# A change to a kernel

A Trainium2 kernel in raw Bass. Each change is traced through the code before it is run; then its result is given, and at the end why.

## The inputs

From the reference program:

~~~python
D_MODEL = 1024
BATCH = 1
SEQ = 256
DEPTH = 1
HEAD_DIM = 64
SCALE = HEAD_DIM ** -0.5
NSA_HEADS = 8
NSA_GROUPS = 2
NSA_HPG = NSA_HEADS // NSA_GROUPS
CMP_LEN = 32
CMP_STRIDE = 16
CMP_HIDDEN = 128
SEL_BLOCK = 64
SEL_TOPN = 8
WINDOW = 256
WIN_QBLOCK = 128
MOBA_HEADS = 4
MOBA_BLOCK = 256
MOBA_TOPK = 3
MEM_LEN = 256
MEM_HEADS = 4
GATHER_QCHUNK = 32
N_BRANCHES = 3
D_FF = -(-8 * D_MODEL // (3 * 256)) * 256
REL_BUCKETS = 32
REL_MAX_DIST = 128
N_BIAS_HEADS = NSA_HEADS + MOBA_HEADS
RMS_EPS = 1e-6
NEG_INF = -1e30
FORCE_SCORE = 1e4
NSA_Q_W = NSA_HEADS * HEAD_DIM
NSA_KV_W = NSA_GROUPS * HEAD_DIM
NSA_GATE_W = NSA_HEADS * 3
MOBA_W = MOBA_HEADS * HEAD_DIM
MEM_W = MEM_HEADS * HEAD_DIM
SPLIT_SIZES = (NSA_Q_W,) + (NSA_KV_W,) * 6 + (NSA_GATE_W,) + (MOBA_W,) * 3 + (MEM_W,) + (D_MODEL,) * N_BRANCHES
IN_WIDTH = sum(SPLIT_SIZES)
kernel_name = 'hybrid_nsa_moba_memory_block'
_drawn_inputs = setup_inputs
def setup_inputs(seed: int = 0) -> dict:
    key = jax.random.key(seed)
    ks = jax.random.split(key, 24)
    def nrm(k, shape, scale):
        return jax.random.normal(k, shape, jnp.float32) * scale
    def gain(k):
        return 1.0 + 0.05 * jax.random.normal(k, (DEPTH, D_MODEL), jnp.float32)
    return {
        'x': nrm(ks[0], (BATCH, SEQ, D_MODEL), 1.0),
        'mem': nrm(ks[1], (BATCH, MEM_LEN, D_MODEL), 1.0),
        'rel_bias': nrm(ks[2], (REL_BUCKETS, N_BIAS_HEADS), 0.1),
        'pre_mix_g': gain(ks[3]),
        'mem_norm_g': gain(ks[4]),
        'post_mix_g': gain(ks[5]),
        'w_in': nrm(ks[6], (DEPTH, D_MODEL, IN_WIDTH), D_MODEL ** -0.5),
        'cmp_pos_k': nrm(ks[7], (DEPTH, CMP_LEN, HEAD_DIM), 0.02),
        'cmp_w1_k': nrm(ks[8], (DEPTH, CMP_LEN * HEAD_DIM, CMP_HIDDEN), (CMP_LEN * HEAD_DIM) ** -0.5),
        'cmp_w2_k': nrm(ks[9], (DEPTH, CMP_HIDDEN, HEAD_DIM), CMP_HIDDEN ** -0.5),
        'cmp_pos_v': nrm(ks[10], (DEPTH, CMP_LEN, HEAD_DIM), 0.02),
        'cmp_w1_v': nrm(ks[11], (DEPTH, CMP_LEN * HEAD_DIM, CMP_HIDDEN), (CMP_LEN * HEAD_DIM) ** -0.5),
        'cmp_w2_v': nrm(ks[12], (DEPTH, CMP_HIDDEN, HEAD_DIM), CMP_HIDDEN ** -0.5),
        'w_mem_kv': nrm(ks[13], (DEPTH, D_MODEL, 2 * MEM_W), D_MODEL ** -0.5),
        'w_nsa_o': nrm(ks[14], (DEPTH, NSA_Q_W, D_MODEL), NSA_Q_W ** -0.5),
        'w_moba_o': nrm(ks[15], (DEPTH, MOBA_W, D_MODEL), MOBA_W ** -0.5),
        'w_mem_o': nrm(ks[16], (DEPTH, MEM_W, D_MODEL), MEM_W ** -0.5),
        'w_mix_out': nrm(ks[17], (DEPTH, D_MODEL, D_MODEL), D_MODEL ** -0.5),
        'pre_ffn_g': gain(ks[18]),
        'post_ffn_g': gain(ks[19]),
        'w_ffn_gate': nrm(ks[20], (DEPTH, D_MODEL, D_FF), D_MODEL ** -0.5),
        'w_ffn_up': nrm(ks[21], (DEPTH, D_MODEL, D_FF), D_MODEL ** -0.5),
        'w_ffn_down': nrm(ks[22], (DEPTH, D_FF, D_MODEL), D_FF ** -0.5),
    }
def setup_inputs(seed=0):
    import zlib
    import numpy as np
    out = dict(_drawn_inputs(seed))
    spreads = {}
    factors = {'mem_norm_g': 2.885, 'cmp_pos_k': 64.0, 'cmp_pos_v': 14.984, 'rel_bias': 3.505}
    for name, (base, spread) in spreads.items():
        noise = np.random.default_rng([zlib.crc32(name.encode()), seed]).standard_normal(out[name].shape)
        drawn = base * np.exp(spread * noise) if base else spread * noise
        out[name] = __import__('jax').numpy.asarray(drawn.astype(out[name].dtype))
    for name, factor in factors.items():
        out[name] = (out[name] * factor).astype(out[name].dtype)
    return out
~~~

## The kernel

This version passes the check below. Parts that the changes do not touch are left out, as marked.

~~~python
from contextlib import ExitStack
import concourse.bass as bass
from concourse import mybir
F32 = mybir.dt.float32
F32R = mybir.dt.float32r
ALU = mybir.AluOpType
ACT = mybir.ActivationFunctionType
AX = mybir.AxisListType.X
P = 128
SEQ = 256
TILES = SEQ // P
D = 1024
KD = D // P
HD = 64
SCALE = HD ** -0.5
NSA_H, GROUPS, HPG = 8, 2, 4
# ... lines 17 to 23 left out
KF = D_FF // P
# ... lines 25 to 29 left out
SLICE = 512
ATT_TAIL = ATT_W - 4 * SLICE
RAW, SUBS = 4, 4
AHEAD = SUBS - 1
B_ATT, B_MEMKV, B_TAIL, B_GATE, B_MOBA, B_MEM, B_GATE_NSA, B_NSA, B_MIX, B_GU, B_DOWN = 0, 4, 5, 6, 10, 12, 14, 16, 18, 20, 31
GU_BLOCKS, GU_W = 11, 256
U_GU, U_DOWN = 32, 54
UNITS = U_DOWN + 2 * KF // 4
V_GATE, V_MOBA, V_MEM, V_GATE_NSA, V_NSA, V_MIX, V_GU, V_DOWN = 24, 40, 42, 44, 52, 56, 2 * U_GU, 2 * U_DOWN
# ... lines 39 to 41 left out
QK_BATCHES = [("compress", 0), ("q", Q_NSA), ("q", Q_NSA + 2), ("k", K_SEL), ("q", Q_MOBA), ("k", K_MOBA), ("k", K_MEM), ("q", Q_MEM)]
QK_COMPRESS, QK_LAST = 0, 7
G_W, MASK_W = 384, 127
G_ROOM = 64
# ... lines 46 to 56 left out
                jobs.append((kind, h, Q_NSA + i, keys, h))
    return jobs
def ends_group(job):
    return job % 4 == 3
# ... lines 61 to 66 stand in the diff
    jobs = job_plan()
    xf = a["x"][0].rearrange("(t p) d -> p t d", p=P)
    memf = a["mem"][0].rearrange("(t p) d -> p t d", p=P)
    gxt, memt = a["gx"], a["memt"].rearrange("(k p) n -> p k n", p=P)
# ... lines 71 to 76 left out
    with ExitStack() as ctx:
        def sb(name, shape, dt=F32, stack=ctx):
            return stack.enter_context(nc.sbuf_tensor(name, shape, dt))
        def psum(name, shape):
            return ctx.enter_context(nc.psum_tensor(name, shape, F32))
        def sem(name):
            return ctx.enter_context(nc.semaphore(name))
# ... lines 84 to 95 stand in the diff
        eps = sb("eps", [P, 1])
        ssq = sb("ssq", [P, 8, TILES])
        part = sb("part", [P, 2, 2, TILES])
        rstd = sb("rstd", [P, 8, TILES])
        small = sb("small", [P, 48])
        with ExitStack() as s:
            memh = sb("memh", [P, KD, SEQ], F32R, s)
            with ExitStack() as early:
                memt0 = sb("memt0", [P, KD, SEQ], F32, early)
            meml = sb("meml", [P, KD, SEQ], F32R, s)
# ... lines 106 to 111 left out
        late = ExitStack()
# ... lines 113 to 147 left out
            jst = sb("jst", [P, 5, JOBS, TILES], F32, s)
        with late:
            ah = sb("ah", [P, KF, SEQ], F32R, late)
# ... lines 151 to 158 stand in the diff
        sbank = psum("sbank", [P, 2, 512])
        ptb = psum("ptb", [P, 512])
        ob = psum("ob", [P, 512])
        quad = [sbank[:, 0], sbank[:, 1], ptb[:], ob[:]]
        loaded = [sem(f"loaded{i}") for i in range(RAW)]
        hi_done = sem("hi_done")
        lo_done = sem("lo_done")
        mm_done = sem("mm_done")
        acc0_done = sem("acc0_done")
        ev = [sem("ev0"), sem("ev1")]
        xd, xsd, memd, memtd = sem("xd"), sem("xsd"), sem("memd"), sem("memtd")
        xtd = [sem(f"xtd{i}") for i in range(5)]
        constd = sem("constd")
        sub0d, sub2d = [sem(f"sub0d{i}") for i in range(2)], sem("sub2d")
        posd, biasd, cmpd, gpostd = sem("posd"), sem("biasd"), sem("cmpd"), sem("gpostd")
        grow_done, g_stored, tb_d = sem("grow_done"), sem("g_stored"), sem("tb_d")
        out_d = sem("out_d")
        zeroed = sem("zeroed")
        dve_c = sem("dve_c")
        ssq_done, root_done, rstd_done = sem("ssq_done"), sem("root_done"), sem("rstd_done")
        tp_done, th_done, tl_done = sem("tp_done"), sem("th_done"), sem("tl_done")
        eps_set, bias_row = sem("eps_set"), sem("bias_row")
        xh_done, xl_done, memh_done, meml_done = sem("xh_done"), sem("xl_done"), sem("memh_done"), sem("meml_done")
        tbc_done = sem("tbc_done")
        qk_pe, qk_ev = sem("qk_pe"), [sem("qk_ev0"), sem("qk_ev1")]
        cmp_pos, cmp_g, cmp_pe, cmp_dve, cmp_act = sem("cmp_pos"), sem("cmp_g"), sem("cmp_pe"), sem("cmp_dve"), sem("cmp_act")
        s_done, x_done, e_done, r_done, p_done = (sem("s_done"), sem("x_done"), sem("e_done"), sem("r_done"),
                                                  sem("p_done"))
        t_done, te_done, pv_done = sem("t_done"), sem("te_done"), sem("pv_done")
        oh_done, ol_done = sem("oh_done"), sem("ol_done")
# ... lines 189 to 197 stand in the diff
            return c - SLICE if c >= SLICE else 3 * SLICE + c
        def prob_cols(kind, t):
            if kind == "mem":
                return 256 * t, 256 * t + 256
            return (0, 128) if t == 0 else (128, 384)
        def turned_pairs(beta):
            kind, first = QK_BATCHES[beta]
            return (qt if kind == "q" else kt)[:, first:first + 2, :]
        def qk_bank(beta):
            bank = ob[:] if beta == QK_LAST else sbank[:, beta % 2]
            return bank.rearrange("p (a n) -> p a n", a=2)
        def compress_bank(kv):
            return (sbank[:, 0], ptb[:])[kv][:, 0:SEQ]
# ... lines 211 to 213 left out
        def half_rows(side):
            return slice(HD * side, HD * side + HD)
        def pair_queries(dst, src):
            return (dst.rearrange("p (i g d) -> p g i d", g=GROUPS, i=HPG),
# ... lines 218 to 242 stand in the diff
                else:
                    load.then_inc(loaded[1], 32)
            plain(2, w_in, 0, SLICE)
            plain(3, w_in, 4, SLICE)
            sp.dma_start(x0[:], xf).then_inc(xd, 16)
            def projection(b):
                w, c, width = (w_memkv, 0, SLICE) if b == B_MEMKV else \
                    (w_in, SLICE * min(b, B_MEMKV), ATT_TAIL if b == B_TAIL else SLICE)
                for half in range(2):
                    plain(2 * b + half, w, 4 * half, c, width)
            projection(2)
            sp.wait_ge(grow_done, 2)
            sp.dma_start(g_scratch, grow[:]).then_inc(g_stored, 16)
            sp.dma_start(memt0[:], memt).then_inc(memtd, 16)
            projection(3)
            sp.dma_start(mems[:], memf).then_inc(memd, 16)
            projection(B_MEMKV)
            sp.wait_ge(g_stored, 16)
            sp.dma_start(tb[:], bass.AP(g_scratch.tensor, 0, [[1, P], [G_W, BIAS_H], [1, SEQ]])).then_inc(tb_d, 16)
            projection(B_TAIL)
            u = 2 * B_GATE
            for gate_blocks, weights in (((2, 3, 4, 5), (w_moba, w_mem)), ((0, 1), ())):
# ... lines 265 to 268 left out
                for w in weights:
                    unit(u, u % RAW, [(raw[:, u % RAW, 2 * n:2 * n + 2, :], w[:, :, SLICE * n:SLICE * n + SLICE])
# ... lines 271 to 275 left out
            for n in range(2):
                for half in range(2):
                    plain(u, w_mix, 4 * half, SLICE * n)
                    u += 1
            def gate_up(i, j):
                for half in range(2):
                    u, slot = U_GU + 2 * i + half, (2 * j + half) % RAW
# ... lines 283 to 292 stand in the diff
                for c in (0, 2):
                    n, k = divmod(4 * j + c, KF)
                    cut.append((raw[:, u % RAW, c:c + 2, :], w_down[:, k:k + 2, SLICE * n:SLICE * n + SLICE]))
                unit(u, u % RAW, cut)
            for t in range(TILES):
                for n in range(2):
                    c = slice(SLICE * n, SLICE * n + SLICE)
                    sp.wait_ge(fin_done[n], t + 1)
                    sp.dma_start(outf[:, t, c], xs[:, t, c]).then_inc(out_d, 16)
            sp.wait_ge(out_d, 16 * 4)
        @block.gpsimd
        def _(pool):
# ... lines 305 to 313 left out
            pool.wait_ge(mm_done, 4)
# ... lines 315 to 323 left out
            for t, seen in ((0, 7), (1, NCMP)):
                src = tb[:, 0:NSA_H, 96 + P * t:97 + P * t]
# ... lines 326 to 330 left out
            for n, (kind, *_r) in enumerate(jobs):
                pool.wait_ge(r_done, n + 1)
                for t in range(TILES):
                    lo, hi = prob_cols(kind, t)
                    ins = nc.gpsimd.tensor_scalar(sx[:, n % 2, lo:hi], sx[:, n % 2, lo:hi], jst[:, 4, n, t:t + 1], 1.0,
                                                  ALU.mult, ALU.mult)
# ... lines 337 to 339 left out
            nc.gpsimd.dma_start(gpost[:], bass.AP(a["post_mix_g"].tensor, 0, [[0, P], [1, D]])).then_inc(gpostd, 16)
            for t in range(TILES):
                pool.wait_ge(ev[t], B_MIX + 2)
# ... lines 343 to 359 stand in the diff
                elif k in (4, 5):
                    act.wait_ge(sub2d, 16)
                else:
                    act.wait_ge(loaded[k // 4], 32)
                nc.scalar.activation(wh[:, k // 2, k % 2], raw[:, k // 4, k % 4], ACT.Copy).then_inc(hi_done, 1)
# ... lines 365 to 372 stand in the diff
                    act.wait_ge(acc0_done, b + 1)
                else:
                    act.wait_ge(mm_done, v_last + 1)
            def round_hi(r, j):
                act.wait_ge(tp_done, 4 * (r - 2) + j + 1)
                bank = quad[j]
                if r == 3:
                    t, k0 = j // 2, 4 * (j % 2)
                    for kk in range(4):
                        g = 2 * KD + k0 + kk
                        ins = nc.scalar.activation(xh[:, k0 + kk, P * t:P * t + P], bank[:, P * kk:P * kk + P], ACT.Copy,
                                                   scale=gcol[:, g:g + 1])
# ... lines 385 to 390 left out
            def x_hi(k):
                act.wait_ge(xtd[k if k < 2 else 1 + k // 2], 16)
                nc.scalar.activation(xh[:, k], xt0[:, k], ACT.Copy, scale=gcol[:, KD + k:KD + k + 1]).then_inc(xh_done, 1)
            def mem_hi(k):
                nc.scalar.activation(memh[:, k], memt0[:, k], ACT.Copy, scale=gcol[:, k:k + 1]).then_inc(memh_done, 1)
            def roots(i, t0=0, t1=TILES):
                nc.scalar.activation(small[:, 2 * i + t0:2 * i + t1], ssq[:, i, t0:t1], ACT.Sqrt, bias=eps[:],
                                     scale=1.0 / D).then_inc(root_done, 1)
# ... lines 399 to 402 left out
            def squares_of(i, src, t):
                nc.scalar.activation(src[:, t], src[:, t], ACT.Square, accum_out=ssq[:, i, t:t + 1]).then_inc(ssq_done, 1)
# ... lines 405 to 410 left out
            def evac_cols(b):
                v_last = 4 * b + 3
                hi_to(v_last + AHEAD)
                act.wait_ge(rstd_done, 2 if b >= B_MEMKV else 1)
                wait_block(b, 0, v_last)
                if b == B_MEMKV:
                    dst, i, w = kvm[:, 0, :], 0, SLICE
                else:
                    w, c = width(v_last), pat_col(SLICE * min(b, B_MEMKV))
                    dst, i = pat[:, 0, c:c + w], 1
                src = acc[:, b % 2, 0, 0:w]
                if b == B_ATT:
                    dst, src = pair_queries(dst, src)
# ... lines 424 to 428 left out
            def compress_input(kv):
                bank = compress_bank(kv)
                for g in range(GROUPS):
                    for jj in range(2):
                        src = bank[HD * g:HD * g + HD, jj:jj + 1]
# ... lines 434 to 466 left out
            nc.scalar.activation(gsig[:], pat[:, :, pat_col(C_GN):pat_col(C_GN) + 3 * NSA_H], ACT.Tanh,
                    scale=0.5).then_inc(cmp_act, 1)
# ... lines 469 to 476 left out
            def evac_gate(b, v_last):
                for t in range(TILES):
# ... lines 479 to 481 left out
                    nc.scalar.activation(gates[:, t, c:c + SLICE], acc[:, b % 2, t], ACT.Tanh,
                                         scale=rstd[:, 4, t:t + 1]).then_inc(ev[t], 1)
            def evac_pt(n):
# ... lines 485 to 487 left out
                nc.scalar.activation(turned[n % 6], ptb[:].rearrange("p (t q) -> p t q", t=2), ACT.Copy).then_inc(te_done, 1)
            def evac_o(n):
                if ends_group(n):
                    p, count = group_output(n)
                    act.wait_ge(pv_done, n // 4 + 1)
                    nc.scalar.activation(oh[:, p:p + count, :], ob[:, 0:256 * count].rearrange("p (a n) -> p a n", a=count),
                                         ACT.Copy).then_inc(oh_done, 1)
            for n in range(JOBS + 2):
                hi_to(V_GATE + n + AHEAD)
                if n == CMP_SLOT:
                    act.wait_ge(t_done, CMP_SLOT)
                    nc.scalar.activation(pct[:], ptb[:], ACT.Copy).then_inc(te_done, 1)
                if n < JOBS:
                    kind = jobs[n][0]
                    act.wait_ge(x_done, n + 1)
                    src = sbank if kind == "mem" else sx
                    if n >= 2:
                        act.wait_ge(t_done, t_count(n - 2))
                    for t in range(TILES):
                        lo, hic = prob_cols(kind, t)
# ... lines 508 to 521 left out
            hi_to(V_NSA - 1 + AHEAD)
            evac_gate(B_GATE_NSA + 1, V_NSA - 1)
            hi_to(V_NSA + 2 + AHEAD)
            for j in range(2):
                round_hi(2, j)
            hi_to(V_MIX + AHEAD)
            for j in range(2, 4):
                round_hi(2, j)
            nc.scalar.preload_act_table(ACT.Sqrt)
            def squares(i, n, t, b, v_last):
# ... lines 532 to 538 stand in the diff
                squares(0, 0, t, B_MIX, V_MIX + 3)
            hi_to(V_MIX + 7)
            squares(0, 1, 0, B_MIX + 1, V_MIX + 7)
            act.wait_ge(sum_done, 1)
            roots(2, 0, 1)
            hi_to(V_GU + 1)
            round_hi(3, 0)
            hi_to(V_GU + 2)
# ... lines 547 to 550 left out
            hi_to(V_GU + 3)
            for j in (2, 3):
                round_hi(3, j)
            hi_to(V_GU + AHEAD + 3)
            for n in range(2):
                act.wait_ge(x1_done[n], 2)
            for t in range(TILES):
                nc.scalar.activation(yb[:, t], xs[:, t], ACT.Square, accum_out=ssq[:, 3, t:t + 1]).then_inc(ssq_done, 1)
            act.wait_ge(ssq_done, 6)
# ... lines 560 to 594 stand in the diff
                hi_to(v_last + AHEAD)
                for t in range(TILES):
                    squares(1, n, t, B_DOWN + n, v_last)
                    if n:
                        act.wait_ge(sum_done, 3 + t)
                        roots(4, t, t + 1)
# ... lines 601 to 611 stand in the diff
                                        ALU.subtract).then_inc(lo_done, 1)
# ... lines 613 to 619 stand in the diff
                chain[0] += 1
                ins.then_inc(dve_c, 1)
                dve.wait_ge(dve_c, chain[0])
            def wait_block(b, t, v_last):
                if t == 0:
                    dve.wait_ge(acc0_done, b + 1)
                else:
                    dve.wait_ge(mm_done, v_last + 1)
            def round_lo(r, j):
                dve.wait_ge(th_done, 4 * (r - 2) + j + 1)
                bank = quad[j]
                if r == 3:
                    t, k0 = j // 2, 4 * (j % 2)
                    for kk in range(4):
# ... lines 634 to 644 left out
            def x_lo(k):
                dve.wait_ge(xh_done, k + 1)
                nc.vector.scalar_tensor_tensor(xl[:, k], xt0[:, k], gcol[:, KD + k:KD + k + 1], xh[:, k].bitcast(F32),
                                               ALU.mult, ALU.subtract).then_inc(xl_done, 1)
            def mem_lo(k):
                dve.wait_ge(memh_done, k + 1)
                nc.vector.scalar_tensor_tensor(meml[:, k], memt0[:, k], gcol[:, k:k + 1], memh[:, k].bitcast(F32),
                                               ALU.mult, ALU.subtract).then_inc(meml_done, 1)
            nc.vector.memset(eps[:], EPS).then_inc(eps_set, 1)
            def reciprocals(i, slot):
                nc.vector.reciprocal(rstd[:, slot, :], small[:, 2 * i:2 * i + 2]).then_inc(rstd_done, 1)
# ... lines 656 to 660 left out
            nc.vector.tensor_scalar(grow[:, MASK_W:MASK_W + SEQ], ob[0:BIAS_H, 0:SEQ], 1.0 / SCALE, None,
                                    ALU.mult).then_inc(grow_done, 1)
            nc.vector.memset(grow[:, 0:MASK_W], MASKED / SCALE)
            nc.vector.memset(grow[:, MASK_W + SEQ:G_W], 0.0).then_inc(grow_done, 1)
# ... lines 665 to 674 left out
            def evac_cols(b):
# ... lines 676 to 678 left out
                if b == B_MEMKV:
                    dst, i, w = kvm[:, 1, :], 0, SLICE
                else:
                    w, c = width(v_last), pat_col(SLICE * min(b, B_MEMKV))
                    dst, i = pat[:, 1, c:c + w], 1
                src = acc[:, b % 2, 1, 0:w]
                if b == B_ATT:
                    dst, src = pair_queries(dst, src)
                nc.vector.tensor_scalar(dst, src, rstd[:, i, 1:2], None, ALU.mult).then_inc(ev[1], 1)
            def compress_input_v():
                bank = compress_bank(1)
                dve.wait_ge(qk_pe, QK_COMPRESS + 1)
                for g in range(GROUPS):
                    for jj in range(2):
                        src = bank[HD * g:HD * g + HD, jj:jj + 1]
# ... lines 694 to 783 left out
            for n in range(JOBS + 2):
                if n < JOBS:
# ... lines 786 to 789 left out
                    else:
                        if n >= 2:
                            dve.wait_ge(t_done, t_count(n - 2))
                        for t in range(TILES):
                            c0, c1 = prob_cols(kind, t)
                            nc.vector.tensor_tensor(sx[:, n % 2, c0:c1], sbank[:, n % 2, c0:c1], tb[:, bh, c1 - c0 - 1::-1],
                                    ALU.add).then_inc(dve_c, 1)
# ... lines 797 to 804 left out
                    nc.vector.tensor_scalar(jst[:, 1, n, :], jst[:, 0, n, :], -SCALE, None, ALU.mult).then_inc(x_done, 1)
# ... lines 806 to 810 left out
                if n < JOBS:
                    dve.wait_ge(e_done, n + 1)
                    if kind in ("sel", "win"):
                        link(nc.vector.reciprocal(jst[:, 3, n, :], jst[:, 2, n, :]))
                        nc.vector.tensor_tensor(jst[:, 4, n, :], jst[:, 3, n, :], gview[:, :, h, 1 if kind == "sel" else 2],
                                ALU.mult).then_inc(r_done, 1)
                    else:
                        nc.vector.reciprocal(jst[:, 4, n, :], jst[:, 2, n, :]).then_inc(r_done, 1)
                if n == CMP_SLOT - 2:
# ... lines 820 to 824 left out
                    for t in range(TILES):
                        f8 = cst[:, 3, NSA_H * t:NSA_H * t + NSA_H]
                        ins = nc.vector.scalar_tensor_tensor(
                            pcz[:, t].rearrange("p g i c -> p (g i) c")[:, :, 0:NCMP], xc[:, t, :, 0:NCMP], row_any[:, t:t + 1],
                            bass.AP(f8.tensor, f8.offset, [f8.ap[0], [1, NSA_H], [0, NCMP]]), ALU.mult, ALU.mult)
                    ins.then_inc(cmp_dve, 1)
                if n >= 2 and ends_group(n - 2):
                    p, count = group_output(n - 2)
                    dve.wait_ge(oh_done, (n - 2) // 4 + 1)
                    nc.vector.tensor_tensor(ol[:, p:p + count, :], ob[:, 0:256 * count].rearrange("p (a n) -> p a n", a=count),
                                            oh[:, p:p + count, :].bitcast(F32), ALU.subtract).then_inc(ol_done, 1)
            merge(B_NSA)
            lo_to(V_NSA + 2 + AHEAD)
            for j in range(2):
                round_lo(2, j)
            merge(B_NSA + 1)
            lo_to(V_MIX + AHEAD)
            for j in range(2, 4):
# ... lines 843 to 850 stand in the diff
                                        ALU.add).then_inc(sum_done, 1)
            def norm(t, root_count, slot, c):
                dve.wait_ge(root_done, root_count)
                nc.vector.reciprocal(rstd[:, slot, t:t + 1], small[:, c + t:c + t + 1]).then_inc(rstd_done, 1)
                dve.wait_ge(rstd_done, root_count)
            def add_residual(i, t, n, slot, signal):
                cols = slice(SLICE * n, SLICE * n + SLICE)
                dve.wait_ge(ev[t], B_MIX + 1 + 2 * i + n)
                nc.vector.scalar_tensor_tensor(xs[:, t, cols], yb[:, t, cols], rstd[:, slot, t:t + 1], xs[:, t, cols],
                                               ALU.mult, ALU.add).then_inc(signal[n], 1)
            dve.wait_ge(gpostd, 16)
            dve.wait_ge(xsd, 16)
            lo_to(V_MIX + 3 + AHEAD)
# ... lines 864 to 873 left out
            lo_to(V_GU + 2)
# ... lines 875 to 879 left out
            lo_to(V_GU + 3)
            add_residual(0, 1, 1, 2, x1_done)
            for j in (2, 3):
                round_lo(3, j)
            lo_to(V_GU + AHEAD + 3)
            dve.wait_ge(root_done, 5)
# ... lines 886 to 916 stand in the diff
                gain(1, 0, t, B_DOWN)
            lo_to(V_DOWN + 21)
            for t in range(TILES):
# ... lines 920 to 924 left out
        @block.tensor
        def _(pe):
            def product(bank, h, l, k, t, slot, s, w, first, last):
                c = slice(P * t, P * t + P)
                nc.tensor.matmul(bank[:, 0:w], h[:, k, c], wh[:, slot, s, 0:w], start=first, stop=False)
                nc.tensor.matmul(bank[:, 0:w], h[:, k, c], wl[:, slot, s, 0:w], start=False, stop=False)
                return nc.tensor.matmul(bank[:, 0:w], l[:, k, c], wh[:, slot, s, 0:w], start=False, stop=last)
            def sub(v, slot, parity, h, l, k0, w, first, last):
                pe.wait_ge(lo_done, v + 1 + SUBS)
                for t in range(TILES):
                    for s in range(2):
                        ins = product(acc[:, parity, t], h, l, k0 + s, t, slot, s, w,
                                      first and s == 0, last and s == 1)
                    if t == 0 and last:
                        ins.then_inc(acc0_done, 1)
                ins.then_inc(mm_done, 1)
            def free_acc(b):
                if b < 2:
                    return
                for t in range(TILES):
                    pe.wait_ge(ev[t], b - 1)
# ... lines 946 to 953 left out
            def first_block(after):
                for k in range(PIECES):
                    slot, s = k // 2, k % 2
                    pe.wait_ge(hi_done, k + 1)
# ... lines 958 to 960 left out
                    pe.wait_ge(lo_done, k + 1)
# ... lines 962 to 988 left out
            def transpose_bank(r, j, src):
                bank = quad[j]
                if r == 3:
                    t, k0 = j // 2, 4 * (j % 2)
# ... lines 993 to 1006 left out
            def qk_batch(beta, blocks_ready, sources):
# ... lines 1008 to 1017 left out
                for i, src in enumerate(sources):
                    dst = compress_bank(i) if beta == QK_COMPRESS else qk_bank(beta)[:, i]
# ... lines 1020 to 1174 left out
            for n in range(2):
                v, b = V_NSA + 2 * n, B_NSA + n
                free_acc(b)
                sub(v, v % SUBS, b % 2, oh, ol, 4, SLICE, True, False)
# ... lines 1179 to 1182 left out
                sub(v + 1, (v + 1) % SUBS, b % 2, oh, ol, 6, SLICE, False, True)
            whole_block(B_MIX, V_MIX, 4, xh, xl, ready=lambda i: pe.wait_ge(tl_done, i + 1),
                        after={0: [lambda: merged_banks(2, 4)]})
            free_acc(B_MIX + 1)
# ... lines 1187 to 1224 stand in the diff
    dist = np.arange(SEQ)
    exact = BUCKETS // 2
    safe = np.maximum(dist, 1).astype(np.float32)
# ... lines 1228 to 1260 left out
~~~

## The check

Each version is built for the chip and then run in the instruction-level simulator with its race detector on. The run must end, and the outputs must be finite and agree with the reference within bounds. A version can fail by a data race, a semaphore race, a deadlock, NaN or inf, wrong values, a read of memory that it has not written, or a refusal by the build. The simulator fills memory that was never written with NaN and refuses most reads of bytes that still belong to an earlier tile.

## Change 1, to the kernel above

~~~diff
--- before.py
+++ after.py
@@ -61,6 +61,15 @@
 CMP_SLOT = 4
 def t_count(job):
     return job + 1 if job < CMP_SLOT - 1 else job + 2
+def unit_of(v):
+    w = v - V_GU
+    if 4 <= w < 4 * GU_BLOCKS:
+        return U_GU + w // 4 * 2 + w % 2, w % 4 // 2
+    return v // 2, v % 2
+def is_features(v):
+    return 4 <= v - V_GU < 4 * GU_BLOCKS
+def holds_features(u):
+    return not isinstance(u, int) or U_GU + 2 <= u < U_DOWN
 def look_ahead(n):
     return AHEAD - 1 if n < 6 else AHEAD
 def build_layer(nc, a, out, g_scratch):
@@ -84,12 +93,12 @@
         raw = sb("raw", [P, RAW, 4, SLICE])
         wh = sb("wh", [P, SUBS, 2, SLICE], F32R)
         wl = sb("wl", [P, SUBS, 2, SLICE], F32R)
-        xh = sb("xh", [P, KD, SEQ], F32R)
         with ExitStack() as early:
-            gx = sb("gx", [P, G_ROOM + KD * SEQ], F32, early)
+            gx = sb("gx", [P, G_ROOM + KD * 2 * SEQ], F32, early)
         sb("gains", [P, G_ROOM])
-        xl = sb("xl", [P, KD, SEQ], F32R)
-        gcol, xt0 = gx[:, 0:3 * KD], gx[:, G_ROOM:].rearrange("p (k n) -> p k n", k=KD)
+        xlh = sb("xlh", [P, KD, 2, SEQ], F32R)
+        xl, xh = xlh[:, :, 0, :], xlh[:, :, 1, :]
+        gcol, xt0 = gx[:, 0:3 * KD], gx[:, G_ROOM:].rearrange("p (k h n) -> p k h n", k=KD, h=2)[:, :, 0, :]
         const0 = sb("const0", [P, P + TILES + GROUPS * NCMP])
         add_groups = const0[:, P + TILES:]
         ident, row_any = const0[:, 0:P], const0[:, P:P + TILES]
@@ -151,8 +160,9 @@
             al = sb("al", [P, KF, SEQ], F32R, late)
             yb = sb("yb", [P, TILES, D], F32, late)
             tmp = sb("tmp", [P, TILES, SLICE], F32, late)
-            silu = sb("silu", [P, TILES, GU_W], F32, late)
-            act_tok = sb("act_tok", [P, TILES, GU_W], F32, late)
+            glu = sb("glu", [P, TILES, 2, GU_W], F32, late)
+            silu, act_tok = glu[:, :, 0, :], glu[:, :, 1, :]
+            rowr = sb("rowr", [P, SEQ], F32, late)
             xs = sb("xs", [P, TILES, D], F32, late)
             gpost = sb("gpost", [P, D], F32, late)
         acc = psum("acc", [P, 2, TILES, 512])
@@ -189,9 +199,19 @@
         silu_done, prod_done, at_done, ah_done, al_done = (sem("silu_done"), sem("prod_done"), sem("at_done"),
                                                            sem("ah_done"), sem("al_done"))
         y_done, m_done = sem("y_done"), sem("m_done")
+        rowr_pe, rowr_done, gate_done = sem("rowr_pe"), sem("rowr_done"), sem("gate_done")
+        copy_done, halves_done = sem("copy_done"), sem("halves_done")
         x1_done, fin_done = [sem("x1_done0"), sem("x1_done1")], [sem("fin_done0"), sem("fin_done1")]
         sq_done, sum_done, scaled = sem("sq_done"), sem("sum_done"), sem("scaled")
         block = ctx.enter_context(nc.Block())
+        def x_columns(k0, k1):
+            return gxt[:, G_ROOM + SEQ * k0:G_ROOM + SEQ * k1].rearrange("p (k n) -> p k n", n=SEQ)
+        def raw_part(slot, part, features):
+            if features:
+                return raw[:, slot].rearrange("p k (g c n) -> p k g c n", g=2, c=2)[:, :, :, part, :]
+            return raw[:, slot, 2 * part:2 * part + 2, :]
+        def part_of(tile, slot):
+            return tile[:, slot].rearrange("p a (b g n) -> p (a b) g n", b=2, g=2)
         def width(v):
             return ATT_TAIL if v // 4 == B_TAIL else SLICE
         def pat_col(c):
@@ -218,25 +238,24 @@
                     src.rearrange("p (g i d) -> p g i d", g=GROUPS, i=HPG))
         @block.sync
         def _(sp):
-            def free_slot(u):
+            def free_slot(u, half):
                 if isinstance(u, int) and u < RAW:
                     return
                 d = u - RAW
-                sp.wait_ge(lo_done, 4 * d + 4 if isinstance(d, int) and d < 2 else 2 * d + 6)
+                freed_at = 4 * d + 4 if isinstance(d, int) and d < 2 else 2 * d + (7 if holds_features(d) and half == 0 else 6)
+                sp.wait_ge(lo_done, freed_at)
             def unit(u, slot, parts):
-                free_slot(u)
+                free_slot(u, slot % 2)
                 for dst, src in parts:
                     sp.dma_start(dst, src).then_inc(loaded[slot], 32 // len(parts))
             def plain(u, src, k0, c0, w=SLICE):
                 unit(u, u % RAW, [(raw[:, u % RAW, :, 0:w], src[:, k0:k0 + 4, c0:c0 + w])])
-            def x_columns(k0, k1):
-                return slice(G_ROOM + SEQ * k0, G_ROOM + SEQ * k1)
             for s in range(2):
                 sp.dma_start(raw[:, 0, s], w_in[:, s, 0:SLICE]).then_inc(sub0d[s], 16)
             sp.dma_start(raw[:, 0, 2:4], w_in[:, 2:4, 0:SLICE]).then_inc(loaded[0], 32)
             for half in range(2):
                 k = 4 + 2 * half
-                sp.dma_start(gx[:, x_columns(k, k + 2)], gxt[:, x_columns(k, k + 2)]).then_inc(xtd[3 + half], 16)
+                sp.dma_start(xt0[:, k:k + 2], x_columns(k, k + 2)).then_inc(xtd[3 + half], 16)
                 load = sp.dma_start(raw[:, 1, 2 * half:2 * half + 2], w_in[:, k:k + 2, 0:SLICE])
                 if half == 0:
                     load.then_inc(sub2d, 16)
@@ -283,10 +302,11 @@
                     unit(u, slot, [(raw[:, slot, :, GU_W * c:GU_W * c + GU_W],
                                     w[:, 4 * half:4 * half + 4, bass.ds(i * GU_W, GU_W)])
                                    for c, w in enumerate((w_gate, w_up))])
-            gate_up(0, 0)
-            with nc.sync.Fori(0, (GU_BLOCKS - 1) // 2) as it:
+            for i in range(3):
+                gate_up(i, i % 2)
+            with nc.sync.Fori(0, (GU_BLOCKS - 3) // 2) as it:
                 for j in range(2):
-                    gate_up(it * 2 + (1 + j), 1 - j)
+                    gate_up(it * 2 + (3 + j), 1 - j)
             for j in range(2 * KF // 4):
                 u = U_DOWN + j
                 cut = []
@@ -343,17 +363,18 @@
             nc.gpsimd.dma_start(gpost[:], bass.AP(a["post_ffn_g"].tensor, 0, [[0, P], [1, D]])).then_inc(gpostd, 16)
         @block.scalar
         def _(act):
-            for i, (k0, k1) in enumerate(((0, 1), (1, 2), (2, 4))):
-                cols = slice(G_ROOM + SEQ * k0 if k0 else 0, G_ROOM + SEQ * k1)
-                nc.scalar.dma_start(gx[:, cols], gxt[:, cols]).then_inc(xtd[i], 16)
+            nc.scalar.dma_start(gx[:, 0:G_ROOM + SEQ], gxt[:, 0:G_ROOM + SEQ]).then_inc(xtd[0], 16)
+            for i, (k0, k1) in ((1, (1, 2)), (2, (2, 4))):
+                nc.scalar.dma_start(xt0[:, k0:k1], x_columns(k0, k1)).then_inc(xtd[i], 16)
             nc.scalar.preload_act_table(ACT.Sqrt)
             split = [0]
-            def hi(v, slot, half, w, first_load):
+            def hi(v, k, slot, part, w, first_load, features):
                 act.wait_ge(loaded[slot], first_load)
                 if not (isinstance(v, int) and v < SUBS):
                     act.wait_ge(mm_done, v - SUBS + 1)
-                k = (2 * slot + half) % SUBS
-                nc.scalar.activation(wh[:, k, :, 0:w], raw[:, slot, 2 * half:2 * half + 2, 0:w], ACT.Copy).then_inc(hi_done, 1)
+                src = raw_part(slot, part, features)
+                dst = part_of(wh, k) if features else wh[:, k, :, 0:w]
+                nc.scalar.activation(dst, src if features else src[:, :, 0:w], ACT.Copy).then_inc(hi_done, 1)
             def first_hi(k):
                 if k < 2:
                     act.wait_ge(sub0d[k], 16)
@@ -365,8 +386,8 @@
             def hi_to(v_end):
                 while split[0] <= min(v_end, 2 * UNITS - 1):
                     v = split[0]
-                    u = v // 2
-                    hi(v, u % RAW, v % 2, width(v), 32 * (u // RAW + 1))
+                    u = unit_of(v)[0]
+                    hi(v, v % SUBS, u % RAW, unit_of(v)[1], width(v), 32 * (u // RAW + 1), is_features(v))
                     split[0] += 1
             def wait_block(b, t, v_last):
                 if t == 0:
@@ -532,7 +553,7 @@
                 wait_block(b, t, v_last)
                 if n:
                     act.wait_ge(sq_done, 4 * i + 2)
-                nc.scalar.activation(tmp[:, t], acc[:, b % 2, t], ACT.Square,
+                nc.scalar.activation(tmp[:, t], acc[:, b % 2, t], ACT.Square, scale=rstd[:, 3, t:t + 1] if i else 1.0,
                         accum_out=part[:, i, n, t:t + 1]).then_inc(sq_done, 1)
             hi_to(V_MIX + 3 + AHEAD)
             for t in range(TILES):
@@ -560,35 +581,66 @@
             roots(3)
             nc.scalar.preload_act_table(ACT.Silu)
             def ffn_hi(i, j, s):
+                block, w = divmod(AHEAD + s, 4)
+                parity = (j + block) % 2
                 v = V_GU + AHEAD + s + 4 * i
-                vj = AHEAD + s + 4 * j
-                hi(v, (vj // 2) % RAW, vj % 2, SLICE, ((V_GU + vj) // 2 // RAW + 1) * 32 + (i - j) * 16)
-            def ffn_ah(i):
-                act.wait_ge(at_done, i + 1)
-                nc.scalar.activation(ah[:, bass.ds(i * 2, 2), :], ptb[:], ACT.Copy).then_inc(ah_done, 1)
-            def ffn_act(i, j, first):
-                for s in range(4):
-                    if not first:
-                        ffn_hi(i, j, s)
-                    if s == 2 and not first:
-                        ffn_ah(i - 1)
+                hi(v, w % SUBS, 2 * parity + w % 2, w // 2, SLICE, (U_GU // RAW + 1) * 32 + (i + (block - parity)) * 16, True)
+            def silu_tokens():
                 for t in range(TILES):
                     if t == 0:
-                        act.wait_ge(acc0_done, i + (B_GU + 1))
+                        act.wait_ge(acc0_done, B_GU + 1)
                     else:
-                        act.wait_ge(mm_done, i * 4 + (V_GU + 4))
-                    if not first:
-                        act.wait_ge(prod_done, i * 2 + (t - 1))
-                    nc.scalar.activation(silu[:, t], acc[:, j % 2, t, 0:GU_W], ACT.Silu,
-                            scale=rstd[:, 3, t:t + 1]).then_inc(silu_done, 1)
+                        act.wait_ge(mm_done, V_GU + 4)
+                    nc.scalar.activation(silu[:, t], acc[:, B_GU % 2, t, 0:GU_W], ACT.Silu,
+                                         scale=rstd[:, 3, t:t + 1]).then_inc(silu_done, 1)
+            def ah_turned():
+                act.wait_ge(at_done, 1)
+                nc.scalar.activation(ah[:, 0:2, :], ptb[:], ACT.Copy).then_inc(ah_done, 1)
+            def second_halves(i, c):
+                act.wait_ge(mm_done, i * 4 + (V_GU + 2 * c + 2))
+                if not isinstance(i, int) or i > 1:
+                    act.wait_ge(al_done, 2 * i + (c - 2))
+                nc.scalar.activation(glu[:, c], acc[:, 1 - c, :, SEQ:2 * SEQ], ACT.Copy).then_inc(copy_done, 1)
+            def silu_features(i, c):
+                act.wait_ge(gate_done, 2 * i + (c - 1))
+                nc.scalar.activation(silu[:, c], silu[:, c], ACT.Silu).then_inc(silu_done, 1)
+            def ah_features(i, c):
+                act.wait_ge(prod_done, 2 * i + (c + 1))
+                nc.scalar.activation(ah[:, bass.ds(i * 2 + c, 1), :], act_tok[:, c:c + 1], ACT.Copy).then_inc(ah_done, 1)
+            def ffn_act(i, j, parts=None):
+                for s in range(4):
+                    block, c = (i - 1, 1) if s < 2 else (i, 0)
+                    if s % 2 == 0:
+                        second_halves(block, c)
+                    if parts is None:
+                        ffn_hi(i, j, s)
+                    elif s < len(parts):
+                        hi_to(parts[s])
+                    (silu_features, ah_features)[s % 2](block, c)
             act.wait_ge(rstd_done, 5)
-            ffn_act(0, 0, True)
-            with nc.scalar.Fori(0, (GU_BLOCKS - 1) // 2) as it:
+            silu_tokens()
+            hi_to(V_GU + 4 + AHEAD + 1)
+            act.wait_ge(rowr_pe, 1)
+            nc.scalar.activation(rowr[:], sbank[:, 0, 0:SEQ], ACT.Copy).then_inc(rowr_done, 1)
+            ah_turned()
+            second_halves(1, 0)
+            hi_to(V_GU + 4 + AHEAD + 2)
+            silu_features(1, 0)
+            hi_to(V_GU + 4 + AHEAD + 3)
+            ah_features(1, 0)
+            ffn_act(2, 0)
+            with nc.scalar.Fori(0, (GU_BLOCKS - 5) // 2) as it:
                 for j in range(2):
-                    ffn_act(it * 2 + (1 + j), 1 - j, False)
-            split[0] = V_GU + 4 * GU_BLOCKS + AHEAD
+                    ffn_act(it * 2 + (3 + j), 1 - j)
+            split[0] = V_GU + 4 * (GU_BLOCKS - 2) + AHEAD
+            for i in (GU_BLOCKS - 2, GU_BLOCKS - 1):
+                ffn_act(i, i % 2, [split[0] + s for s in range(4)])
+            second_halves(GU_BLOCKS - 1, 1)
+            hi_to(V_DOWN + AHEAD)
+            silu_features(GU_BLOCKS - 1, 1)
+            hi_to(V_DOWN + 1 + AHEAD)
+            ah_features(GU_BLOCKS - 1, 1)
             hi_to(V_DOWN + 2 + AHEAD)
-            ffn_ah(GU_BLOCKS - 1)
             nc.scalar.preload_act_table(ACT.Sqrt)
             for n in range(2):
                 v_last = V_DOWN + 11 * n + 10
@@ -601,11 +653,14 @@
         @block.vector
         def _(dve):
             split = [0]
-            def lo(v, slot, half, w):
+            def lo(v, k, slot, part, w, features):
                 dve.wait_ge(hi_done, v + 1 + SUBS)
-                k = (2 * slot + half) % SUBS
-                nc.vector.tensor_tensor(wl[:, k, :, 0:w], raw[:, slot, 2 * half:2 * half + 2, 0:w],
-                                        wh[:, k, :, 0:w].bitcast(F32), ALU.subtract).then_inc(lo_done, 1)
+                src = raw_part(slot, part, features)
+                if features:
+                    nc.vector.tensor_tensor(part_of(wl, k), src, part_of(wh, k).bitcast(F32), ALU.subtract).then_inc(lo_done, 1)
+                else:
+                    nc.vector.tensor_tensor(wl[:, k, :, 0:w], src[:, :, 0:w], wh[:, k, :, 0:w].bitcast(F32),
+                                            ALU.subtract).then_inc(lo_done, 1)
             def first_lo(k):
                 dve.wait_ge(hi_done, k + 1)
                 nc.vector.tensor_tensor(wl[:, k // 2, k % 2], raw[:, k // 4, k % 4], wh[:, k // 2, k % 2].bitcast(F32),
@@ -613,7 +668,7 @@
             def lo_to(v_end):
                 while split[0] <= min(v_end, 2 * UNITS - 1):
                     v = split[0]
-                    lo(v, v // 2 % RAW, v % 2, width(v))
+                    lo(v, v % SUBS, unit_of(v)[0] % RAW, unit_of(v)[1], width(v), is_features(v))
                     split[0] += 1
             chain = [0]
             def link(ins):
@@ -843,8 +898,11 @@
                 round_lo(2, j)
             def gain(i, n, t, b0):
                 dve.wait_ge(sq_done, 4 * i + 2 * n + t + 1)
-                nc.vector.tensor_tensor(yb[:, t, SLICE * n:SLICE * n + SLICE], acc[:, (b0 + n) % 2, t],
-                                        gpost[:, SLICE * n:SLICE * n + SLICE], ALU.mult).then_inc(ev[t], 1)
+                y, bank, g = yb[:, t, SLICE * n:SLICE * n + SLICE], acc[:, (b0 + n) % 2, t], gpost[:, SLICE * n:SLICE * n + SLICE]
+                if i:
+                    nc.vector.scalar_tensor_tensor(y, bank, rstd[:, 3, t:t + 1], g, ALU.mult, ALU.mult).then_inc(ev[t], 1)
+                else:
+                    nc.vector.tensor_tensor(y, bank, g, ALU.mult).then_inc(ev[t], 1)
             def sum_halves(i, t):
                 dve.wait_ge(sq_done, 4 * i + 2 + t + 1)
                 nc.vector.tensor_tensor(ssq[:, 2 * i + 2, t:t + 1], part[:, i, 0, t:t + 1], part[:, i, 1, t:t + 1],
@@ -886,31 +944,60 @@
             reciprocals(3, 3)
             dve.wait_ge(rstd_done, 5)
             def ffn_lo(i, j, s):
-                vj = AHEAD + s + 4 * j
-                lo(V_GU + AHEAD + s + 4 * i, (vj // 2) % RAW, vj % 2, SLICE)
-            def ffn_al(i):
-                dve.wait_ge(ah_done, i + 1)
-                nc.vector.tensor_tensor(al[:, bass.ds(i * 2, 2), :], ptb[:].rearrange("p (k n) -> p k n", k=2),
-                                        ah[:, bass.ds(i * 2, 2), :].bitcast(F32), ALU.subtract).then_inc(al_done, 1)
-            def ffn_dve(i, j, first):
+                block, w = divmod(AHEAD + s, 4)
+                lo(V_GU + AHEAD + s + 4 * i, w % SUBS, 2 * ((j + block) % 2) + w % 2, w // 2, SLICE, True)
+            def products_tokens():
+                for t in range(TILES):
+                    dve.wait_ge(silu_done, t + 1)
+                    nc.vector.tensor_tensor(act_tok[:, t], acc[:, B_GU % 2, t, GU_W:2 * GU_W], silu[:, t],
+                                            ALU.mult).then_inc(prod_done, 1)
+            def al_turned():
+                dve.wait_ge(ah_done, 1)
+                nc.vector.tensor_tensor(al[:, 0:2, :], ptb[:].rearrange("p (k n) -> p k n", k=2),
+                                        ah[:, 0:2, :].bitcast(F32), ALU.subtract).then_inc(al_done, 1)
+            def sums_features(i, c):
+                dve.wait_ge(copy_done, 2 * i + (c - 1))
+                nc.vector.tensor_tensor(glu[:, c], acc[:, 1 - c, :, 0:SEQ], glu[:, c], ALU.add).then_inc(halves_done, 1)
+                dve.wait_ge(halves_done, 2 * i + (c - 1))
+                nc.vector.tensor_tensor(silu[:, c], silu[:, c], rowr[:], ALU.mult).then_inc(gate_done, 1)
+            def products_features(i, c):
+                dve.wait_ge(silu_done, 2 * i + (c + 1))
+                nc.vector.tensor_tensor(act_tok[:, c], act_tok[:, c], silu[:, c], ALU.mult).then_inc(prod_done, 1)
+            def al_features(i, c):
+                dve.wait_ge(ah_done, 2 * i + c)
+                nc.vector.tensor_tensor(al[:, bass.ds(i * 2 + c, 1), :], act_tok[:, c:c + 1], ah[:, bass.ds(i * 2 + c, 1), :].bitcast(F32),
+                                        ALU.subtract).then_inc(al_done, 1)
+            def ffn_dve(i, j, parts=None):
                 for s in range(4):
-                    if not first:
+                    block, c = (i - 1, 1) if s < 2 else (i, 0)
+                    if s % 2 == 0:
+                        sums_features(block, c)
+                    if parts is None:
                         ffn_lo(i, j, s)
-                    if s == 2 and not first:
-                        ffn_al(i - 1)
-                for t in range(TILES):
-                    dve.wait_ge(silu_done, i * 2 + (t + 1))
-                    if not first:
-                        dve.wait_ge(at_done, i)
-                    nc.vector.scalar_tensor_tensor(act_tok[:, t], acc[:, j % 2, t, GU_W:2 * GU_W], rstd[:, 3, t:t + 1],
-                                                   silu[:, t], ALU.mult, ALU.mult).then_inc(prod_done, 1)
-            ffn_dve(0, 0, True)
-            with nc.vector.Fori(0, (GU_BLOCKS - 1) // 2) as it:
+                    elif s < len(parts):
+                        lo_to(parts[s])
+                    (products_features, al_features)[s % 2](block, c)
+            products_tokens()
+            lo_to(V_GU + 4 + AHEAD + 1)
+            al_turned()
+            dve.wait_ge(rowr_done, 1)
+            sums_features(1, 0)
+            lo_to(V_GU + 4 + AHEAD + 2)
+            products_features(1, 0)
+            lo_to(V_GU + 4 + AHEAD + 3)
+            al_features(1, 0)
+            ffn_dve(2, 0)
+            with nc.vector.Fori(0, (GU_BLOCKS - 5) // 2) as it:
                 for j in range(2):
-                    ffn_dve(it * 2 + (1 + j), 1 - j, False)
-            split[0] = V_GU + 4 * GU_BLOCKS + AHEAD
-            lo_to(V_DOWN + 2 + AHEAD)
-            ffn_al(GU_BLOCKS - 1)
+                    ffn_dve(it * 2 + (3 + j), 1 - j)
+            split[0] = V_GU + 4 * (GU_BLOCKS - 2) + AHEAD
+            for i in (GU_BLOCKS - 2, GU_BLOCKS - 1):
+                ffn_dve(i, i % 2, [split[0] + s for s in range(4)])
+            sums_features(GU_BLOCKS - 1, 1)
+            lo_to(V_DOWN + AHEAD)
+            products_features(GU_BLOCKS - 1, 1)
+            lo_to(V_DOWN + 1 + AHEAD)
+            al_features(GU_BLOCKS - 1, 1)
             dve.wait_ge(gpostd, 32)
             lo_to(V_DOWN + 10 + AHEAD)
             for t in range(TILES):
@@ -1187,38 +1274,54 @@
             by_tiles(B_MIX + 1, V_MIX + 4, 4, xh, xl, 0, after={(1, 2): [lambda: new_x_bank(0, 0), lambda: new_x_bank(0, 1)]})
             free_acc(B_GU)
             by_tiles(B_GU, V_GU, 4, xh, xl, 0, ready=4, after={(0, 2): [lambda: new_x_bank(1, 0)], (0, 3): [lambda: new_x_bank(1, 1)]})
+            def features_sub(v, slot, c, half):
+                pe.wait_ge(lo_done, v + 1 + SUBS)
+                h, l = part_of(wh, slot), part_of(wl, slot)
+                for gu in range(2):
+                    for kk in range(4):
+                        k = 4 * half + kk
+                        nc.tensor.matmul(acc[:, 1 - c, gu], h[:, kk, gu], xlh[:, k].rearrange("p h n -> p (h n)"),
+                                         start=(k == 0), stop=False)
+                        ins = nc.tensor.matmul(acc[:, 1 - c, gu, SEQ:2 * SEQ], l[:, kk, gu], xh[:, k], start=False, stop=(k == KD - 1))
+                ins.then_inc(mm_done, 1)
             def ffn_body(i, j, first):
-                if first:
-                    free_acc(B_GU + 1)
-                else:
-                    pe.wait_ge(prod_done, i * 2 - 2)
                 for s in range(4):
-                    sub(i * 4 + (V_GU + s), s, j, xh, xl, 2 * s, SLICE, s == 0, s == 3)
-                    if s == 1:
-                        ffn_turn_at(i)
-            def ffn_turn_at(i):
-                pe.wait_ge(prod_done, i * 2)
-                if not isinstance(i, int) or i > 1:
-                    pe.wait_ge(al_done, i - 1)
-                for kk in range(2):
-                    for t in range(TILES):
-                        ins = nc.tensor.transpose(ptb[:, 256 * kk + P * t:256 * kk + P * t + P],
-                                                  act_tok[:, t, P * kk:P * kk + P], ident)
-                ins.then_inc(at_done, 1)
+                    if first and s == 0:
+                        free_acc(B_GU + 1)
+                    elif first and s == 2:
+                        pe.wait_ge(prod_done, 2)
+                    elif s % 2 == 0:
+                        pe.wait_ge(halves_done, 2 * i + (s // 2 - 3))
+                    slot = s
+                    features_sub(i * 4 + (V_GU + s), slot, s // 2, s % 2)
+                    if first and s == 0:
+                        pe.wait_ge(rstd_done, 5)
+                        for t in range(TILES):
+                            r = rstd[:, 3, t:t + 1]
+                            ins = nc.tensor.transpose(sbank[:, 0, P * t:P * t + P],
+                                                      bass.AP(r.tensor, r.offset, [r.ap[0], [0, P]]), ident)
+                        ins.then_inc(rowr_pe, 1)
+                    if first and s == 1:
+                        pe.wait_ge(prod_done, 2)
+                        for kk in range(2):
+                            for t in range(TILES):
+                                ins = nc.tensor.transpose(ptb[:, 256 * kk + P * t:256 * kk + P * t + P],
+                                                          act_tok[:, t, P * kk:P * kk + P], ident)
+                        ins.then_inc(at_done, 1)
             ffn_body(1, 1, True)
             ffn_body(2, 0, False)
             with nc.tensor.Fori(0, (GU_BLOCKS - 3) // 2) as it:
                 for j in range(2):
                     ffn_body(it * 2 + (3 + j), 1 - j, False)
             for n in range(2):
-                pe.wait_ge(prod_done, 2 * (GU_BLOCKS - 1 + n))
+                pe.wait_ge(halves_done, 2 * (GU_BLOCKS - 1) - 1 + n)
+                if n == 0:
+                    pe.wait_ge(al_done, 2 * (GU_BLOCKS - 1) - 1)
                 for i in range(11 if n == 0 else 8):
                     v = V_DOWN + 11 * n + i
+                    if n == 0 and i == 10:
+                        pe.wait_ge(al_done, 2 * (GU_BLOCKS - 1) + 1)
                     sub(v, v % SUBS, (B_DOWN + n) % 2, ah, al, 2 * i, SLICE, i == 0, i == 10)
-                    if n == 0 and i == 1:
-                        ffn_turn_at(GU_BLOCKS)
-                    if n == 0 and i == 8:
-                        pe.wait_ge(al_done, GU_BLOCKS)
             by_tiles(B_DOWN + 1, V_DOWN + 19, 3, ah, al, 16, first=False)
 def bucket_onehot():
     import numpy as np
~~~

### Trace

1. Hunks in order.
- New `unit_of`, `is_features`, `holds_features`: map split index v to load unit and part.
- `gx` doubles per k; `xh`, `xl` become halves of `xlh`; `xt0` is the h=0 half.
- `silu`, `act_tok` become halves of `glu`; `rowr` (1 KiB) is added.
- New semaphores `rowr_pe, rowr_done, gate_done, copy_done, halves_done`; helpers `x_columns`, `raw_part`, `part_of`.
- SP: `free_slot` takes `half`; x loads go to `xt0`; gate/up loads are peeled to 3 blocks.
- ACT: `hi` gets k, part and layout; new `second_halves`, `silu_features`, `ah_features`; `Square` scale for i=1.
- DVE: matching `lo`, `sums_features`, `products_features`, `al_features`; `gain` multiplies by `rstd[:, 3]`.
- PE: `features_sub` replaces `sub` for gate/up blocks 1 to 10; `rowr` transposes; `ffn_turn_at` is gone; new waits before the down blocks.

2. Memory overlay. `gx` is 64+4096 floats, and `gains` 64 plus `xlh` 4096 cover the same bytes. `xt0[:, k]` starts at 64+512k, exactly where `xl[:, k]` lies; `xh[:, k]` is 256 floats further. Does `x_hi` destroy input? It writes the h=1 half only, and `x_lo` rewrites `xt0[:, k]` in place after `xh_done`. The first load puts 64+256 floats at the start, so k=0 lands properly. Total growth is only `rowr`.

3. Weight layout. A unit holds 4 k, gate in columns 0:256 and up in 256:512. `raw_part` gives [P,4,2,128] with c=part. `part_of(wh, k)` gives [P,4,2,128] over 1024 contiguous floats. `h[:, kk, gu]` is 128x128, and the moving operand `xlh[:, k]` is 512 wide, one bank. Columns 0:256 gather h·xl, columns 256:512 gather h·xh plus l·xh. `start=(k == 0)` opens each bank once for each gu, so the later writes accumulate.

4. Slot release. `lo` for v brings `lo_done` to v+5. Block i half 0 is last read at v=64+4i+2, count 71+4i = 2d+7 with d=32+2i. Half 1 is last read at 64+4i+3, count 72+4i = 2d+6 with d=33+2i. Block 0 (d=32, 33) is not features: 2d+6. In the SP loop the first trip is i=3, d=34, features, as the non-int branch assumes. Units 54 to 57 have d=50 to 53, features by number. The counts agree.

5. `ffn_hi` load counts. For block B the unit is 32+2B+half and needs 32·(9+B//2) = 288+16·(B−B%2). The code gives `(U_GU // RAW + 1) * 32` = 288 plus (i+block−parity)·16. Equal at B=3 (320) and at B=9 (416).

6. Start of block 1. PE s=0 waits `lo_done` 73; DVE has run `lo_to(70)`, reaching 75. It writes `acc[:, 1]` after `free_acc(21)`. s=2 writes `acc[:, 0]` after `prod_done` 2, so the token products have read it. `rowr_pe` follows `rstd_done` 5; transposing a zero-step broadcast of `rstd` yields rstd per token on every partition. ACT `hi` for 72 needs `mm_done` 69, given by s=0. No cycle here.

7. `glu` reuse. `second_halves(1, 0)` overwrites `silu[:, 0]` and `act_tok[:, 0]`: ACT has passed `at_done` 1 in `ah_turned`, and the PE transposes waited for `prod_done` 2. From i=2 the wait `al_done` 2i+c−2 is exactly `al_features(i-1, c)`. Closed for a middle trip, i=5, c=1: count 9 = 2·4+1.

8. Bank reuse. PE s=0 of block i waits `halves_done` 2i−3, which is block i−1, c=0; s=2 waits 2i−2, c=1. `sums_features` itself follows `copy_done`, so both the ACT and DVE reads are over. DVE waits `halves_done` before reusing `silu[:, c]`, and `products_features` follows a `silu_done` that follows `gate_done`. Could PE down block 0 start early? It waits `halves_done` 19 (block 10, c=0, bank pair 1 = B_DOWN%2) and `al_done` 19, so `al` k up to 19 is written; i=10 waits 21.

9. Scale. Silu sees gate·`rowr`; up stays unscaled. `gain` and `Square` with i=1 multiply by `rstd[:, 3]` per token. Block 0 products also drop the rstd on up, so all of the hidden columns match.

10. What did the removed `sub` calls signal besides `mm_done`? `sub` has `if t == 0 and last: ins.then_inc(acc0_done, 1)`. Old blocks 1 to 10 ran it with `s == 3`, one increment each, matching the old wait `acc0_done, i + (B_GU + 1)`. `features_sub` has only `ins.then_inc(mm_done, 1)`, and nothing in the new `ffn_body` touches `acc0_done`.

11. Who still waits on `acc0_done` afterwards? `silu_tokens` waits B_GU+1 = 21, reached by block 20. Then ACT `squares(1, n, t, B_DOWN + n, v_last)` calls `wait_block(b, t, v_last)`, and its t=0 branch is the unchanged `act.wait_ge(acc0_done, b + 1)`. With b=31 that is 32. By one increment for each block (index b gives b+1, as the wait at 21 confirms), the count is 21 after block 20, and stays 21 through the ten feature blocks. The down block n=0 adds one at `last`, making 22. The second down block, if it signals likewise, makes 23. 32 is out of reach.

12. Can anything else supply it? The body of `by_tiles` is left out, but it is unchanged and was called for the same B_DOWN+1 block with the count exact at one per block. Ten extra increments have no source. ACT therefore halts at `squares(1, 0, 0, ...)`; `sq_done` never reaches 5, DVE `gain(1, 0, t, B_DOWN)` waits for ever, `fin_done` never rises, and SP never finishes.

13. Ranking. No earlier race, illegal operand or unwritten read turned up in steps 2 to 9. The missing `acc0_done` increments hold on every schedule: the forecast is a hang at the first down-projection square.

Verdict before the run: it deadlocks (chance of passing: 3 in 100).

### Result

The version deadlocked.

~~~text
DeadlockException: Deadlock detected!
simulate(): machine quiescent with 56 timeline(s) still parked — deadlock:
  core 0 I-1221: parked on SemWait { wait: SyncWait { sync_type: semaphore, id: 107, ant_name: Some("acc0_done"), wait_mode: sem_ge_imm, wait_value: Some(32), wait_reg: None }, receive_overhead_ns: 8 }
  core 0 I-2213: parked on SemWait { wait: SyncWait { sync_type: semaphore, id: 180, ant_name: Some("sq_done"), wait_mode: sem_ge_imm, wait_value: Some(5), wait_reg: None }, receive_overhead_ns: 7 }
[cut]
~~~

## Trying a fix

Steps 10 and 11 found this fault. The message's first entry, I-1221, is the `acc0_done` wait for 32, `b + 1` with `b` = `B_DOWN` = 31. Entry I-2213 is DVE's `sq_done` wait for 5. The rest is cut. A repair can supply the ten block increments where `features_sub` dropped them.

~~~diff
--- before.py
+++ after.py
@@ -1284,4 +1284,6 @@
                                          start=(k == 0), stop=False)
                         ins = nc.tensor.matmul(acc[:, 1 - c, gu, SEQ:2 * SEQ], l[:, kk, gu], xh[:, k], start=False, stop=(k == KD - 1))
+                    if gu == 0 and c == 1 and half == 1:
+                        ins.then_inc(acc0_done, 1)
                 ins.then_inc(mm_done, 1)
             def ffn_body(i, j, first):
~~~

Each of the ten feature blocks now adds one increment, on a matmul that does not carry `mm_done`. The count goes from 21 to 31, and the first down block makes it 32. Only PE raises the semaphore, so its increments stay ordered; the first new one also follows `prod_done` 2, hence the wait for 21. No space is added. The output tail has not yet run, so wrong values or a later fault could still show there, though recounting found none. Chance of passing: 90 in 100.

The patched version passed the check.

The run confirms that the ten restored increments let both waits be met and that the output tail agrees with the reference; the patched version was not run on a chip. The patch cures the fault. It adds no wait and gives up no overlap or part of the change. Another place would be ACT's `act.wait_ge(acc0_done, b + 1)`, with ten taken off for the blocks from `B_DOWN` on.

## Why change 1 failed

The deciding rule is counting in the code: a wait by absolute value needs every earlier increment. Before the change, blocks 21 to 30 ran `sub`, whose `if t == 0 and last:` line protected the count. The wait cannot be met on a chip either. The Trainium skill's "Debugging Trainium Hangs" names unsatisfiable semaphore waits as a cause of hangs (chip: not run).

The trace in hindsight. The forecast was right, by the real cause; steps 10 and 11 decided it and hold. Step 12 leaned on the left-out body of `by_tiles`, inferring one increment per block. Block 31 runs `sub`, printed, but blocks 19 and 20 also run `by_tiles`, so the count of 21 before it rests on the same inference, which the wait of 21 and the pass of the patched version support. The trace named no second fault, and that pass, in the simulator, supports its closures on slots, `glu` reuse and scaling.

To carry over. When a new routine replaces one that signalled several semaphores, list every increment the old one made and recount each later wait by absolute value, even where the replaced blocks no longer have a waiter of their own.
